# A change to a kernel

A Trainium2 kernel in raw Bass. Each change is traced through the code before it is run; then its result is given, and at the end why.

## The inputs

From the reference program:

~~~python
D_MODEL = 1024
BATCH = 1
SEQ = 512
DEPTH = 1
CHUNK = 64
EPS = 1e-6
RWKV_HEAD = 64
RWKV_HEADS = 8
RWKV_WIDTH = RWKV_HEADS * RWKV_HEAD
DECAY_LORA = 64
ICLR_LORA = 64
GATE_LORA = 128
GN_EPS = 64e-5
MLSTM_HEADS = 4
MLSTM_DK = 64
MLSTM_DV = 128
MLSTM_QK = MLSTM_HEADS * MLSTM_DK
MLSTM_WIDTH = MLSTM_HEADS * MLSTM_DV
CONV_WIDTH = 4
GATE_SOFTCAP = 15.0
MIX_WIDTH = RWKV_WIDTH + MLSTM_WIDTH
RWKV_COLS = 3 * RWKV_WIDTH + DECAY_LORA + ICLR_LORA + GATE_LORA
MLSTM_COLS = 2 * MLSTM_QK + 2 * MLSTM_WIDTH + 2 * MLSTM_HEADS
IN_COLS = RWKV_COLS + MLSTM_COLS
N_GROUPS = 4
EXPERTS_PER_GROUP = 8
N_EXPERTS = N_GROUPS * EXPERTS_PER_GROUP
TOP_K = 2
D_EXPERT = 256
D_CONV = D_MODEL
CONV_WIDTH_2 = 31
SSM_EXPAND = 2
D_INNER = SSM_EXPAND * D_MODEL
HEAD_DIM = 64
N_SSM_HEADS = D_INNER // HEAD_DIM
D_STATE = 128
SSM_CONV_WIDTH = 4
D_XBC = D_INNER + 2 * N_GROUPS * D_STATE
D_FF = ((8 * D_MODEL // 3 + 255) // 256) * 256
NORM_EPS = 1e-6
LN_EPS = 1e-5
def setup_inputs(seed=0):
    out = dict(first_inputs(seed))
    for name, value in second_inputs(seed + 1).items():
        if name != "x":
            out[name + "_2"] = value
    return out
def setup_inputs(seed=0):
    import zlib
    import numpy as np
    out = dict(_drawn_inputs(seed))
    spreads = {}
    factors = {'ada_b': 4.462,
     'mix_norm_w': 7.935,
     'rwkv_w_up': 22.04,
     'rwkv_k_k': 200.0,
     'rwkv_k_a': 4.494,
     'rwkv_gn_w': 64.0,
     'rwkv_gn_b': 200.0,
     'mlstm_conv_b': 200.0,
     'mlstm_i_b': 64.0,
     'mlstm_hn_w': 64.0,
     'ffn_norm_w': 31.816,
     'moe_b_group': 64.0,
     'moe_b_router': 64.0,
     'b_ada_mix_2': 5.571,
     'conv_dw_b_2': 8.0,
     'conv_ln_w_2': 3.976,
     'conv_ln_b_2': 35.732,
     'ssm_conv_b_2': 8.0,
     'd_skip_2': 8.0,
     'ssm_norm_w_2': 3.068,
     'b_ada_ffn_2': 4.781,
     'rwkv_w0': 8.0,
     'mlstm_conv_w': 8.0,
     'mlstm_f_b': 8.0}
    for name, (base, spread) in spreads.items():
        noise = np.random.default_rng([zlib.crc32(name.encode()), seed]).standard_normal(out[name].shape)
        drawn = base * np.exp(spread * noise) if base else spread * noise
        out[name] = __import__('jax').numpy.asarray(drawn.astype(out[name].dtype))
    for name, factor in factors.items():
        out[name] = (out[name] * factor).astype(out[name].dtype)
    return out
~~~

## The kernel

This version passes the check below. Parts that the changes do not touch are left out, as marked.

~~~python
from contextlib import ExitStack
import numpy as np
import concourse.bass as bass
from concourse import mybir
ALU = mybir.AluOpType
ACT = mybir.ActivationFunctionType
F32 = mybir.dt.float32
F32R = mybir.dt.float32r
AX = mybir.AxisListType
P = 128
T = 512
D = 1024
LN_EXP = "natural_log_exp_and_others"
KD = D // P
TT = T // P
RING = 6
MORE = 18
UNIT = 8 * P
# ... lines 19 to 26 left out
CAP = 15.0
# ... lines 28 to 32 left out
CAP_E = 64
# ... lines 34 to 36 left out
F_TILES = 22
# ... lines 38 to 50 left out
COL, NCOL = {}, 0
# ... lines 52 to 74 left out
FIRST = 6
SH_M, SC_M, G_M, SH_F, SC_F, G_F = (8 * i for i in range(6))
SH_2, SC_2, G_2, SH_3, SC_3, G_3 = (48 + 8 * i for i in range(6))
# ... lines 78 to 227 left out
class Steps:
    def __init__(self, engine, semaphore):
        self.engine, self.semaphore, self.count = engine, semaphore, 0
    def mark(self, instruction):
        instruction.then_inc(self.semaphore, 1)
        self.count += 1
    def wait(self):
        self.engine.wait_ge(self.semaphore, self.count)
def two_block_program(nc, x_d, w_d, mod_w_d, c_d, col_d, con_d, sma_d, lora_d, combine_d, h_d, y_d, x_kept_d, out_d):
    with ExitStack() as ctx:
        signals = {}
        def S(name):
            while name in GOES_ON:
                name = GOES_ON[name][0]
            if name not in signals:
                signals[name] = ctx.enter_context(nc.semaphore(name))
            return signals[name]
        def at_count(name, n):
            semaphore = S(name)
            while name in GOES_ON:
                name, before = GOES_ON[name]
                n = n + before
            return semaphore, n
# ... lines 251 to 257 left out
        xT = sb("xT", [P, KD, T])
        hT = sb("hT", [P, KD, T])
# ... lines 260 to 262 left out
        mod = sb("mod", [P, 96])
        late = sb("late", [P, 3, D])
        rstd = sb("rstd", [P, 2, T])
# ... lines 266 to 272 left out
        bank = [ctx.enter_context(nc.psum_tensor(f"bank{b}", [P, T], F32)) for b in range(8)]
        def area(offset, *shape):
            n = int(np.prod(shape))
            assert offset + n <= AW, (offset, n)
            v = arena[:, offset:offset + n]
            if len(shape) == 2:
                v = v.rearrange("p (a b) -> p a b", a=shape[0])
            if len(shape) == 3:
                v = v.rearrange("p (a b c) -> p a b c", a=shape[0], b=shape[1])
            return v
        def column(name, i=0, rows=P):
            return col[0:rows, COL[name] + i:COL[name] + i + 1]
        def constant(name, i=0, n=P, rows=P):
            return con[0:rows, CON[name] + i * n:CON[name] + i * n + n]
        def row_to_all(row, rows, lo=0):
# ... lines 288 to 292 left out
        ident, ones, head_ones = constant("ident"), constant("ones"), constant("head_ones")
# ... lines 294 to 314 left out
        def hi_unit(u):
            if u < OUT_FIRST:
                return hi_ring_1[u % 2][:, :]
            if u < SPLIT_1:
                return hi_out[u % 2][:, :]
            if u < MIX_FIRST + 2:
                return hi_start_2[:, u - MIX_FIRST, :]
            if u < MIX_FIRST + IN_UNITS:
                return hi_in_2[(u - MIX_FIRST) % 3]
            if u < FFN_FIRST:
                return hi_ring_2[:, u % 2, :]
            return hi_ffn[(u - FFN_FIRST) % 3]
# ... lines 327 to 334 left out
        gates_hi_r = ctx.enter_context(nc.sbuf_tensor("gates_hi", [P, 8, 8], F32R))
        ring_r = halves("lo_ring", "ring", 0, RING, UNIT)
# ... lines 337 to 356 left out
        def x_in(t, lo=0, n=T):
            return r_proj[:, t, PAD + lo:PAD + lo + n]
        at = {}
# ... lines 360 to 366 left out
        def m_rows(row, lo=0, n=T):
# ... lines 368 to 448 left out
        def act_mlstm_gates(act, steps):
            act.wait_ge(*at_count("gate_bias", 2))
            for i, row in enumerate((g_row, f_row)):
                act.wait_ge(*at_count("gates_done", i + 1))
                act.activation(m_rows(row), bank[at[("gate", i)]][0:MH, :], ACT.Tanh, bias=m_small[0:MH, i:i + 1],
                               scale=1 / CAP).then_inc(S("gate_raw"), 1)
# ... lines 455 to 602 left out
        sums = area(23656, RW, T)
# ... lines 604 to 636 left out
        def pe_rwkv(pe, mm, flip, take, out_half):
# ... lines 638 to 789 left out
            for c in range(2 * TT):
                tt, half = divmod(c, 2)
# ... lines 792 to 960 left out
        def dve_rwkv(dve, steps, modulate, mod_bias, half_add):
# ... lines 962 to 969 left out
            for n in range(RW):
                dve.tensor_tensor(rate[:, n, :], sums[:, n, :], rate[:, n, :], ALU.subtract).then_inc(S("rate_before"), 1)
            steps.wait()
# ... lines 973 to 975 left out
            steps.wait()
# ... lines 977 to 979 left out
            steps.wait()
# ... lines 981 to 989 left out
            steps.wait()
# ... lines 991 to 1019 left out
            steps.wait()
# ... lines 1021 to 1052 left out
            for c in range(2 * TT):
                tt, half = divmod(c, 2)
# ... lines 1055 to 1085 left out
            steps.wait()
# ... lines 1087 to 1090 left out
        def pool_rwkv(pool, steps, lower_out):
# ... lines 1092 to 1112 left out
            for tt in range(TT - 1):
# ... lines 1114 to 1118 left out
                steps.wait()
# ... lines 1120 to 1181 left out
        def pe_moe(pe, mm, flip, take, unit, freed):
# ... lines 1183 to 1199 left out
            for n in range(2 * TT):
                for i in range(2):
                    half = slice(CAP_E * i, CAP_E * i + CAP_E)
# ... lines 1203 to 1256 left out
        def act_moe(act, steps):
            act.wait_ge(*at_count("norm_ffn_std", 1))
            for i in range(2 * TT):
                tt, half = divmod(i, 2)
                act.wait_ge(*at_count("h_turned", i + 1))
                act.activation(h_tok[:, tt, half * 512:half * 512 + 512], bank[at[("h_tok", i)]][:, :], ACT.Identity,
                               bias=column("zero"), scale=token_rstd[:, tt:tt + 1]).then_inc(S("h_tok"), 1)
# ... lines 1264 to 1267 left out
            act.activation(exp_g[:, :, :], exp_g[:, :, :], ACT.Exp).then_inc(S("group_exp"), 1)
            act.wait_ge(*at_count("second_arg", 1))
            act.activation(tiny[:, 4 * TT:5 * TT], tiny[:, 4 * TT:5 * TT], ACT.Exp).then_inc(S("second_exp"), 1)
# ... lines 1271 to 1276 left out
        def act_dense(act):
# ... lines 1278 to 1280 left out
            act.activation(rstd[:, 1, :], bank[5][:, :], ACT.Copy).then_inc(S("combine_t"), 1)
# ... lines 1282 to 1299 left out
        def dve_moe(dve, steps):
# ... lines 1301 to 1308 left out
            steps.wait()
# ... lines 1310 to 1317 left out
            def step(ins):
                steps.mark(ins)
                steps.wait()
# ... lines 1321 to 1338 left out
            steps.wait()
# ... lines 1340 to 1372 left out
        def dve_dense(dve, pick, w1, w2):
# ... lines 1374 to 1380 left out
            for k in range(KD):
                dve.scalar_tensor_tensor(dense_h[:, k, :], xT[:, k, :], gain[:, k:k + 1], rstd[:, 1, :], ALU.mult, ALU.mult).then_inc(S("dense_h"), 1)
            for k in range(KD):
                dve.wait_ge(*at_count("dense_h", k + 1))
                dve.tensor_scalar(dense_h[:, k, :], dense_h[:, k, :], mod[:, SH_F + k:SH_F + k + 1], None, ALU.add).then_inc(S("dense_h"), 1)
# ... lines 1386 to 1429 left out
        def pe_sparse(pe, mm, flip, weights):
# ... lines 1431 to 1455 left out
            def down(p):
                w = [weights(p, 8 + i) for i in range(4)]
                pe.wait_ge(*at_count("sparse_act", p + 1))
                for half in range(2):
                    if p:
                        pe.wait_ge(*at_count("sparse_y", p * 2 + (half - 1)))
# ... lines 1462 to 1485 left out
        def act_sparse(act):
            def rows_out(p, par):
                for i in range(2):
                    act.wait_ge(*at_count("rows_turned", p * 2 + (i + 1)))
                    for n in range(4):
                        k = 4 * i + n
                        last = act.activation(rows_t[:, par, k * P:k * P + P], bank[i][:, n * P:n * P + P], ACT.Identity,
                                              bias=mod[:, SH_F + k:SH_F + k + 1], scale=gain[:, k:k + 1])
# ... lines 1494 to 1518 left out
            for tt in range(TT):
                act.wait_ge(*at_count(f"picked{tt}", 32))
                act.activation(y_pick[:, 2 * tt, :], y_pick[:, 2 * tt, :], ACT.Identity, bias=column("zero"),
                               scale=choice_w[0][:, tt:tt + 1]).then_inc(S("y_scaled"), 1)
        def dve_sparse(dve):
# ... lines 1524 to 1526 left out
            def rows_back(p, par, stored, units):
                for half in range(2):
                    if half == 0:
                        dve.wait_ge(*at_count("sparse_down", p + 1))
                        if stored is not None:
                            dve.wait_ge(*at_count(f"y_stored{par}", stored))
                    else:
                        dve.wait_ge(*at_count("unit_done", units + at["moe_units"]))
                    dve.tensor_copy(y_rows[:, par, half * 512:half * 512 + 512], bank[4 + half][:, :]).then_inc(S("sparse_y"), 1)
# ... lines 1536 to 1572 left out
        SH = 8
# ... lines 1574 to 1610 left out
        DT, DTW, ACS = range(3)
# ... lines 1612 to 1618 left out
        def pe_mix2(pe, mm, flip, take, project, project_both, norm_added, rotation):
# ... lines 1620 to 1690 left out
            def dt_rows(k):
                hi, lo = h_tiles[k]
# ... lines 1693 to 1711 left out
            mm(out[:, 3 * P:4 * P], ones[0:NE, :], last_rows[0:NE, :]).then_inc(S("ssm_cols_done"), 1)
# ... lines 1713 to 1799 left out
        def act_mix2(act, steps):
# ... lines 1801 to 1806 left out
            def after(*key):
                upper_through(at[("unit",) + key] + 1)
                act.wait_ge(*at_count("unit_done", at[("unit",) + key]))
# ... lines 1810 to 1827 left out
            def xbc_silu(g, *turns):
                for r in turns:
# ... lines 1830 to 1832 left out
                    act.activation(x, x, ACT.Silu, bias=column("ssm_conv_b_2", channel(g, i))).then_inc(S("xbc"), 1)
            def squares(g):
                for j in range(4):
                    act.wait_ge(*at_count("y_gated", 4 * g + j + 1))
                    act.activation(xbc_of[g % 2][:, j, :], y_ssm[:, 4 * g + j, :], ACT.Square).then_inc(S("group_square"), 1)
            def mean_out(g):
# ... lines 1839 to 1841 left out
                act.activation(group_gain, bank[at[("group_sum", g)]][:, :], ACT.Identity, bias=column("eps_norm"), scale=1 / 512).then_inc(S("group_mean"), 1)
            def gain_out(g):
                act.wait_ge(*at_count("group_mean", g + 1))
                steps.mark(act.activation(group_gain, group_gain, ACT.Ln))
                steps.wait()
                act.activation(group_gain, group_gain, ACT.Exp, scale=-0.5).then_inc(S("group_gain"), 1)
# ... lines 1848 to 1852 left out
            def decays(g, j):
# ... lines 1854 to 1856 left out
                for o in range(2):
# ... lines 1858 to 1861 left out
                    for tt in range(TT):
                        last = act.activation(seg[m % 4][:, tt * P:tt * P + P], bank[at[("acs", m)]][:, tt * P:tt * P + P], ACT.Exp,
                                              bias=ssm_col(ACS, tt, g)[:, m % SH:m % SH + 1], scale=-1.0)
# ... lines 1865 to 1868 left out
                act.activation(exp_acs[n % 2], bank[at[("exp_acs", n)]][:, :], ACT.Exp, scale=-1.0).then_inc(S("exp_acs"), 1)
# ... lines 1870 to 1877 left out
            act.activation(a_pos[0:NE, :], column("a_log_2", 0, NE), ACT.Exp).then_inc(S("a_pos"), 1)
            act.wait_ge(*at_count("dt_done", 1))
            act.wait_ge(*at_count("norm_mix2_h", KD))
            act.activation(row_dt[0:NE, :], bank[at[("dt",)]][0:NE, :], ACT.Identity, bias=column("dt_bias_2", 0, NE)).then_inc(S("dt_raw"), 1)
# ... lines 1882 to 1884 left out
            steps.wait()
            steps.mark(act.activation(row_tmp[0:NE, :], row_tmp[0:NE, :], ACT.Exp, scale=-1.0))
            steps.wait()
            act.activation(row_tmp[0:NE, :], row_tmp[0:NE, :], ACT.Ln, bias=column("one", rows=NE)).then_inc(S("dt_log"), 1)
# ... lines 1889 to 1893 left out
            act.activation(row_tmp[0:NE, :], row_tmp[0:NE, :], ACT.Exp).then_inc(S("end_exp"), 1)
# ... lines 1895 to 1902 left out
            act.activation(last_exp[:, :], bank[at[("ssm_cols",)]][:, 3 * P:4 * P], ACT.Exp, scale=-1.0).then_inc(S("ssm_cols"), 1)
# ... lines 1904 to 1945 left out
            for k in range(KD):
                act.wait_ge(*at_count("ln_centred", k + 1))
                act.activation(ln_square[:, k, :], conv_y[:, k, :], ACT.Square).then_inc(S("ln_square"), 1)
# ... lines 1949 to 1955 left out
            act.activation(ln_gain, bank[at[("ln_var",)]][:, :], ACT.Ln, bias=column("eps_ln"), scale=1 / D).then_inc(S("ln_log"), 1)
            act.wait_ge(*at_count("ln_log", 1))
            act.activation(ln_gain, ln_gain, ACT.Exp, scale=-0.5).then_inc(S("ln_std"), 1)
            for k in range(KD):
# ... lines 1960 to 1962 left out
                act.activation(conv_hi_r[:, k, :], conv_y[:, k, :], ACT.Silu, bias=column("conv_ln_b_2", k)).then_inc(S("conv_hi"), 1)
                act.activation(conv_y[:, k, :], conv_y[:, k, :], ACT.Silu, bias=column("conv_ln_b_2", k)).then_inc(S("conv_act"), 1)
# ... lines 1965 to 1978 left out
            act.wait_ge(*at_count("unit_done", at[("unit", "conv_out", KD - 1)]))
# ... lines 1980 to 1987 left out
            for n in range(KD):
                act.wait_ge(*at_count("unit_done", at[("unit", "g_ssm", n)]))
                act.wait_ge(*(at_count("merged", n - 1) if n >= 2 else at_count("y_diag_done", SH * NG)))
                act.activation(sig[n % 2], bank[at[("g_ssm", n)]][:, :], ACT.Sigmoid).then_inc(S("sig"), 1)
                if n == KD - 1:
                    act.dma_start(xT[:, :, :].rearrange("p a b -> p (a b)"), x_kept_d[:, 0:KD * T]).then_inc(S("x_back"), 16)
                    act.dma_start(rstd[:, 0, :], x_kept_d[:, KD * T:]).then_inc(S("x_back"), 16)
# ... lines 1995 to 1998 left out
        def dve_mix2(dve, steps, modulate, mod_bias):
# ... lines 2000 to 2003 left out
            def gate_u(g):
                for i in range(2):
                    u = bank[at[("conv_a", g, i)]]
                    dve.wait_ge(*at_count("conv_gate", 2 * g + i + 1))
                    dve.wait_ge(*at_count("unit_done", at[("unit", "conv_a", g, i)]))
# ... lines 2009 to 2053 left out
            def state_out(g, tt):
                if tt:
# ... lines 2056 to 2058 left out
                    steps.wait()
# ... lines 2060 to 2092 left out
            def merge_conv(n):
                dve.wait_ge(*at_count("sig", n + 1))
                dve.wait_ge(*at_count("unit_done", at[("unit", "conv_out", n)]))
# ... lines 2096 to 2104 left out
            steps.wait()
            steps.mark(dve.tensor_scalar(row_tmp[0:NE, :], row_dt[0:NE, :], a_pos[0:NE, :], None, ALU.mult))
            steps.wait()
            steps.mark(dve.tensor_tensor_scan(row_acs[0:NE, :], constant("reset128", 0, T, NE), row_tmp[0:NE, :], 0.0, ALU.mult, ALU.add))
            steps.wait()
# ... lines 2110 to 2166 left out
            for k in range(KD):
                dve.scalar_tensor_tensor(conv_y[:, k, :], bank[at[("ln_mean",)]][:, :], -1 / D, conv_y[:, k, :], ALU.mult, ALU.add).then_inc(S("ln_centred"), 1)
# ... lines 2169 to 2200 left out
            for n in range(KD):
                dve.wait_ge(*at_count("sig", KD + n + 1))
                dve.wait_ge(*at_count("unit_done", at[("unit", "ssm_out", n)]))
# ... lines 2204 to 2214 left out
            for k in range(KD):
                dve.scalar_tensor_tensor(xT[:, k, :], xT[:, k, :], column("final_norm_w", k), rstd[:, 0, :], ALU.mult, ALU.mult).then_inc(S("kept"), 1)
            dve.wait_ge(*at_count("mod", 5))
            dve.wait_ge(*at_count("kept", KD))
            for n in range(KD):
                dve.wait_ge(*at_count("unit_done", at[("unit", "w_out2", n)]))
                dve.scalar_tensor_tensor(xT[:, n, :], bank[at[("w_out2", n)]][:, :], mod[:, G_2 + n:G_2 + n + 1], xT[:, n, :],
# ... lines 2222 to 2226 left out
                if n > 1:
                    dve_add_squares(dve, "norm_ffn2", n - 1)
        ffn_act = area(0, F_TILES, T)
        ffn_silu = area(11264, 2, T)
# ... lines 2231 to 2248 stand in the diff
                act.activation(ffn_hi_r[:, n, :], ffn_act[:, n, :], ACT.Copy).then_inc(S("ffn_hi"), 1)
            for n in range(F_TILES):
                act.wait_ge(*at_count("unit_done", at[("unit", "ffn_gate", n)]))
                if n >= 2:
# ... lines 2253 to 2257 left out
            upper(F_TILES - 1)
        def dve_ffn2(dve, steps):
# ... lines 2260 to 2262 left out
            for n in range(F_TILES):
                dve.wait_ge(*at_count("ffn_silu", n + 1))
                dve.wait_ge(*at_count("unit_done", at[("unit", "ffn_up", n)]))
                dve.tensor_tensor(ffn_act[:, n, :], ffn_silu[:, n % 2, :], bank[at[("ffn_up", n)]][:, :], ALU.mult).then_inc(S("ffn_act"), 1)
                if n:
# ... lines 2268 to 2279 stand in the diff
            dve.wait_ge(*at_count(name + "_square", k + 1))
            if k > 1:
                dve.wait_ge(*at_count(name + "_added", k - 1))
            dve.tensor_tensor(hT[:, 0, :], hT[:, 0, :], hT[:, k, :], ALU.add).then_inc(S(name + "_added"), 1)
        def act_std(act, steps, name, eps="eps_norm", into=1):
            act.wait_ge(*at_count(name + "_sum", 1))
            steps.mark(act.activation(rstd[:, into, :], bank[at[(name, "sum")]][:, :], ACT.Ln, bias=column(eps), scale=1 / D))
            steps.wait()
            act.activation(rstd[:, into, :], rstd[:, into, :], ACT.Exp, scale=-0.5).then_inc(S(name + "_std"), 1)
        def act_shift(act, name, shift):
            for k in range(KD):
                act.wait_ge(*at_count(name + "_scaled", k + 1))
                act.activation(hT[:, k, :], hT[:, k, :], ACT.Identity, bias=mod[:, shift + k:shift + k + 1]).then_inc(S(name + "_h"), 1)
        def dve_norm(dve, steps, name, weight, scale, weight_2=None, between=None):
            if scale is not None:
                steps.mark(dve.scalar_tensor_tensor(gain[:, :], mod[:, scale:scale + KD], 1.0,
                                                    col[:, COL[weight]:COL[weight] + KD], ALU.add, ALU.mult))
                steps.wait()
            if weight_2 is not None:
                steps.mark(dve.tensor_tensor(gain[:, :], gain[:, :], col[:, COL[weight_2]:COL[weight_2] + KD], ALU.mult))
                steps.wait()
            dve.wait_ge(*at_count(name + "_std", 1))
            for k in range(KD):
                g = gain[:, k:k + 1] if scale is not None else column(weight, k)
                dve.scalar_tensor_tensor(hT[:, k, :], xT[:, k, :], g, rstd[:, 1, :], ALU.mult, ALU.mult).then_inc(
                    S(name + ("_scaled" if scale is not None else "_h")), 1)
                if between is not None and k:
                    between(k - 1)
            if between is not None:
                between(KD - 1)
        def act_shift_split(act, name, shift, upper_r):
            for k in range(KD):
                act.wait_ge(*at_count(name + "_scaled", k + 1))
                act.activation(upper_r[:, k, :], hT[:, k, :], ACT.Identity, bias=mod[:, shift + k:shift + k + 1]).then_inc(S(name + "_hi"), 1)
# ... lines 2314 to 2319 left out
        def act_upper(act, u):
# ... lines 2321 to 2329 left out
            act.activation(hi_unit(u), ring[:, u % RING, :], ACT.Copy).then_inc(S("split_hi"), 1)
        def pool_lower(pool, first, count, before):
            def lower(u, done):
                pool.wait_ge(*at_count("split_hi", done))
                pool.tensor_tensor(ring_r[:, u % RING, :], ring[:, u % RING, :], hi_unit(u).bitcast(F32), ALU.subtract).then_inc(S("split"), 1)
# ... lines 2335 to 2353 left out
        def pool_split(pool, first, count, before, homes=2):
            def split(u, landed, used, done):
                pool.wait_ge(*at_count(f"landed{u % RING}", landed))
                pool.wait_ge(*at_count("unit_done", used))
                hi, w = hi_unit(u), ring[:, u % RING, :]
                pool.tensor_tensor(hi, w, column("zero").broadcast_to([P, UNIT]), ALU.add).then_inc(S("split_hi"), 1)
                pool.wait_ge(*at_count("split_hi", done))
                pool.tensor_tensor(ring_r[:, u % RING, :], w, hi.bitcast(F32), ALU.subtract).then_inc(S("split"), 1)
# ... lines 2362 to 2375 left out
        def _(pe):
            unsplit = [FIRST]
            unit = [0]
            turn = [0]
            freed = [None] * 8
            def mm(out, lhsT, rhs, start=True, stop=True):
                return pe.matmul(out, lhsT, rhs, start=start, stop=stop, skip_group_check=True)
# ... lines 2383 to 2385 left out
            def take(key, freed_by, b=None):
                if b is None:
                    b = turn[0] % rotation[0]
                    turn[0] = (b + 1) % rotation[0]
                if freed[b] is not None:
                    pe.wait_ge(*at_count(*freed[b]))
                freed[b] = freed_by
                at[key] = b
                return bank[b]
            def project_split(key, freed_by, rhs, ready, counts, b=None):
                out = None
                n = len(rhs)
                for u in range(-(-n // 8)):
                    w_hi, w_lo = (w.rearrange("p (k n) -> p k n", k=8) for w in (
                        hi_unit(unit[0]), ring_r[:, unit[0] % RING, :]))
                    unit[0] += 1
                    pe.wait_ge(*at_count("split", unit[0] - unsplit[0]))
                    if out is None:
                        out = take(key, freed_by, b)
                    for k in range(min(8, n - 8 * u)):
                        i = 8 * u + k
                        if counts:
                            pe.wait_ge(*(at_count(ready, counts[i]) if isinstance(counts[i], int) else at_count(*counts[i])))
                        hi, lo = rhs[i]
                        mm(out[:, :], w_hi[:, k, :], hi, i == 0, False)
                        mm(out[:, :], w_lo[:, k, :], hi, False, False)
# ... lines 2412 to 2417 stand in the diff
                    pairs.append([w.rearrange("p (k n) -> p k n", k=8) for w in (hi_unit(unit[0]), ring_r[:, unit[0] % RING, :])])
                    unit[0] += 1
                    at[("unit",) + key] = unit[0]
                pe.wait_ge(*at_count("split", unit[0] - unsplit[0]))
                for key, freed_by, b in keys:
                    outs.append(take(key, freed_by, b))
                for k in range(KD):
# ... lines 2425 to 2427 left out
                    hi, lo = rhs[k]
                    for out, (w_hi, w_lo) in zip(outs, pairs):
                        mm(out[:, :], w_hi[:, k, :], hi, k == 0, False)
                        mm(out[:, :], w_lo[:, k, :], hi, False, False)
                        last = mm(out[:, :], w_hi[:, k, :], lo, False, k == KD - 1)
                        if k == KD - 1:
                            last.then_inc(S("unit_done"), 1)
            def norm_add(name, out, k, by=ones):
                pe.wait_ge(*at_count(name + "_square", k + 1))
                last = mm(out[:, :], by, hT[:, k, :], k == 0, k == KD - 1)
                if k == KD - 1:
                    last.then_inc(S(name + "_sum"), 1)
            def norm_added(name, out):
                pe.wait_ge(*at_count(name + "_added", KD - 2))
                mm(out[:, :], ones, hT[:, 0, :], True, False)
                pe.wait_ge(*at_count(name + "_square", KD))
                mm(out[:, :], ones, hT[:, KD - 1, :], False, True).then_inc(S(name + "_sum"), 1)
# ... lines 2445 to 2448 left out
            def first_units():
                outs = [take(("m", u), ("m_proj", u + 1)) for u in range(FIRST)]
                for k in range(KD):
                    hi, lo = h_tiles[k]
# ... lines 2453 to 2467 left out
            pe.wait_ge(*at_count("ones", 1))
# ... lines 2469 to 2475 left out
            for i in range(2):
                out = take(("gate", i), ("gate_raw", i + 1))
                for k in range(KD):
                    w_hi, w_lo = (w[:, k, 4 * i:4 * i + 4] for w in (gates_hi_r, gates_lo_r))
                    hi, lo = h_tiles[k]
# ... lines 2481 to 2503 left out
            def out_half(part, n, b=None):
                j, odd = divmod(n, 2)
                w_hi, w_lo = (w.rearrange("p (n k m) -> p n k m", n=2, k=4)[:, odd, :, :] for w in (
                    hi_unit(unit[0]), ring_r[:, unit[0] % RING, :]))
                if not odd:
                    pe.wait_ge(*at_count("split", unit[0] + 1 - unsplit[0]))
                out = take(("w_out", part, n), ("x_mix" if part else "x_half", n + 1), b)
                for k in range(4):
# ... lines 2512 to 2514 left out
                    hi, lo = y_tiles[4 * part + k]
# ... lines 2516 to 2526 left out
            pe.wait_ge(*at_count("mod", 4))
# ... lines 2528 to 2537 left out
            for n in range(KD):
                out_half(1, n, (here + n % 4) % 8)
                if n == 0:
                    out = take(("norm_ffn", "sum"), ("norm_ffn_std", 1), (here + 4) % 8)
# ... lines 2542 to 2548 left out
            for tt in range(TT):
                mm(out[:, tt:tt + 1], hT[:, 0, tt * P:tt * P + P], ones[:, 0:1], tt == 0, False)
            pe.wait_ge(*at_count("norm_ffn_square", KD))
            for tt in range(TT):
                last = mm(out[:, tt:tt + 1], hT[:, KD - 1, tt * P:tt * P + P], ones[:, 0:1], False, True)
            last.then_inc(S("norm_ffn_sum"), 1)
            pe_moe(pe, mm, flip, take, unit, freed)
            out = take(("norm_mix2", "sum"), ("norm_mix2_std", 1), 0)
            pe.wait_ge(*at_count("norm_weight", 2))
            for k in range(KD):
                pe.wait_ge(*at_count("norm_out_square", k + 1))
                last = mm(out[:, :], norm_weight[:, k:k + 1].broadcast_to([P, P]), x_square[:, k, :], k == 0, k == KD - 1)
            last.then_inc(S("norm_mix2_sum"), 1)
            at["first_split"] = unit[0]
# ... lines 2563 to 2569 stand in the diff
            def load_mod(i):
                if i < MOD_ARENA:
                    slot, into = i % MOD_RING, mod_ring[:, i % MOD_RING, :]
                    if i >= MOD_RING:
                        sp.wait_ge(*at_count("mod_used", i - MOD_RING + 1))
# ... lines 2575 to 2590 left out
            x_flat = xT[:, :, :].rearrange("p a b -> p (a b)")
            sp.dma_start(silu_c, c_d[0:1, :].broadcast_to([P, D])).then_inc(S("c_landed"), 16)
# ... lines 2593 to 2622 left out
            sp.dma_start(silu_c2, c_d[1:2, :].broadcast_to([P, D])).then_inc(S("c_2_landed"), 16)
# ... lines 2624 to 2687 left out
            for k in range(KD):
                sp.wait_ge(*at_count("x_moe", k + 1))
                sp.dma_start(x_kept_d[:, k * T:k * T + T], xT[:, k, :]).then_inc(S("x_kept"), 16)
# ... lines 2691 to 2697 left out
            for u in range(54):
                load_late(out_units + u)
                if u == 19:
                    sp.wait_ge(*at_count("group_sum_done", NG))
                    sp.dma_start(silu_c, c_d[1:2, :].broadcast_to([P, D])).then_inc(S("c_3_landed"), 16)
# ... lines 2703 to 2710 left out
            with sp.Fori(out_units // RING + 9, rounds) as i:
                for u in range(RING):
                    sp.wait_ge(*at_count("unit_done", (i - 1) * RING + u + 1))
                    sp.dma_start(ring[:, u, :], w_d[i * RING + u]).then_inc(S(f"landed{u}"), 16)
# ... lines 2715 to 2724 stand in the diff
            act.wait_ge(*at_count("c_landed", 16))
            act.activation(silu_c, silu_c, ACT.Silu).then_inc(S("silu_c"), 1)
            act.preload_act_table_set(LN_EXP)
            for k in range(KD):
# ... lines 2729 to 2733 left out
            act_std(act, steps, "norm_mix")
# ... lines 2735 to 2741 left out
            for t in range(M_TILES):
                if t >= FIRST:
                    act_upper(act, t + 2)
                act.wait_ge(*at_count("unit_done", at[("unit", "m", t)]))
# ... lines 2746 to 2748 left out
            def r_tile(t):
                if M_TILES + t + 2 < in_units:
                    act_upper(act, M_TILES + t + 2)
                act.wait_ge(*at_count("unit_done", at[("unit", "r", t)]))
# ... lines 2753 to 2782 left out
            steps.mark(act.activation(token_rstd, bank[at[("norm_ffn", "sum")]][:, 0:TT], ACT.Ln, bias=column("eps_norm"), scale=1 / D))
            steps.wait()
            act.activation(token_rstd, token_rstd, ACT.Exp, scale=-0.5).then_inc(S("norm_ffn_std"), 1)
            act_moe(act, steps)
            for k in range(KD):
                act.wait_ge(*at_count("x_moe", k + 1))
                act.activation(x_square[:, k, :], xT[:, k, :], ACT.Square).then_inc(S("norm_out_square"), 1)
            act_std(act, steps, "norm_mix2", "eps_square")
            act.wait_ge(*at_count("x_kept", 16 * KD))
            act_shift_split(act, "norm_mix2", SH_2, mix_h_hi_r)
            act_std(act, steps, "norm_out", into=0)
            act.wait_ge(*at_count("norm_out_std", 1))
            act.dma_start(x_kept_d[:, KD * T:], rstd[:, 0, :]).then_inc(S("kept_stored"), 16)
            act_mix2(act, steps)
            for k in range(KD):
                act.wait_ge(*at_count("x_mix2", k + 1))
                act_square(act, "norm_ffn2", k)
# ... lines 2800 to 2809 stand in the diff
            def modulate(lo, hi):
                for i in range(lo, hi):
                    if i < MOD_ARENA:
                        slot, landed, w = i % MOD_RING, 16 * (i // MOD_RING + 1), mod_ring[:, i % MOD_RING, :]
                    elif i < MOD_LATE:
# ... lines 2815 to 2824 left out
                    dve.scalar_tensor_tensor(w, w, 1.0, silu_c2 if 48 <= i < MOD_OUT else silu_c, ALU.mult, ALU.mult, accum_out=mod[:, mod_column(i):mod_column(i) + 1]).then_inc(S("mod_used"), 1)
            def mod_bias(lo, hi):
                dve.wait_ge(*at_count("mod_used", hi))
                dve.tensor_tensor(mod[:, lo:hi], mod[:, lo:hi], col[:, COL["ada_b"] + lo:COL["ada_b"] + hi], ALU.add).then_inc(S("mod"), 1)
            def early_gain(k):
                dve.wait_ge(*at_count("mod_used", 2 * k + 2))
                both = slice(SH_M + k, SC_M + k + 1, SC_M - SH_M)
                bias = slice(COL["ada_b"] + SH_M + k, COL["ada_b"] + SC_M + k + 1, SC_M - SH_M)
                steps.mark(dve.tensor_tensor(mod[:, both], mod[:, both], col[:, bias], ALU.add))
                steps.wait()
# ... lines 2835 to 2842 left out
            for k in range(KD):
                steps.wait()
                dve.scalar_tensor_tensor(hT[:, k, :], xT[:, k, :], gain[:, k:k + 1], rstd[:, 1, :], ALU.mult, ALU.mult).then_inc(S("norm_mix_scaled"), 1)
# ... lines 2846 to 2850 left out
            dve.engine_nop().then_inc(S("mod"), 1)
# ... lines 2852 to 2884 left out
            def half_add(part, n):
                if part == 0 and n == 0:
                    dve.wait_ge(*at_count("mod", 2))
# ... lines 2888 to 2890 left out
                else:
                    dve.wait_ge(*at_count("unit_done", at[("unit", "w_out", part, n)]))
                if part:
                    dve.wait_ge(*at_count("x_half", n + 1))
                dve.scalar_tensor_tensor(xT[:, n, :], bank[at[("w_out", part, n)]][:, :], mod[:, G_M + n:G_M + n + 1], xT[:, n, :],
                                         ALU.mult, ALU.add).then_inc(S("x_mix" if part else "x_half"), 1)
            dve_rwkv(dve, steps, modulate, mod_bias, half_add)
            dve.wait_ge(*at_count("mod", 4))
            steps.mark(dve.scalar_tensor_tensor(gain[:, :], mod[:, SC_F:SC_F + KD], 1.0, col[:, COL["ffn_norm_w"]:COL["ffn_norm_w"] + KD], ALU.add, ALU.mult))
            steps.wait()
# ... lines 2901 to 2906 left out
            for n in range(KD):
                half_add(1, n)
                if n > 1:
                    dve_add_squares(dve, "norm_ffn", n - 1)
            dve_moe(dve, steps)
            dve.wait_ge(*at_count("x_moe", KD))
            dve_norm(dve, steps, "norm_mix2", "norm_mix_w_2", SC_2, weight_2="final_norm_w", between=lambda k: dve_lower(dve, "norm_mix2", SH_2, mix_h_hi_r, k))
            dve_mix2(dve, steps, modulate, mod_bias)
# ... lines 2915 to 2922 stand in the diff
            pool.memset(early_ones, 1.0).then_inc(S("ones"), 1)
            pool_lower(pool, FIRST, M_TILES + R_TILES - FIRST, FIRST)
            def lower_out(j):
                u = OUT_FIRST + j
                pool.wait_ge(*at_count("split_hi", u + 1))
                pool.tensor_tensor(ring_r[:, u % RING, :], ring[:, u % RING, :], hi_unit(u).bitcast(F32), ALU.subtract).then_inc(S("split"), 1)
# ... lines 2929 to 2949 left out
def weight_stream(a):
    w_in, w2 = a["w_in"][0], a["w_in_2"][0]
    parts = [_units(w_in, slice(1792, 1792 + 1536)), _units(w_in, slice(0, 1792))]
# ... lines 2953 to 3039 left out
def lora_array(a):
    up = np.concatenate([a["rwkv_w_up"][0], a["rwkv_a_up"][0]], axis=0)
    return np.ascontiguousarray(np.concatenate([up, a["rwkv_g_up"][0]], axis=1))
def kernel(**inputs):
    import concourse.bacc as _bacc
    from concourse.bass_utils import run_bass_kernel_spmd as _run
    a = {k: np.asarray(v) for k, v in inputs.items()}
    arrays = {
        "x_dram": np.ascontiguousarray(a["x"][0].reshape(T, KD, P).transpose(2, 1, 0).reshape(P, KD * T)),
        "weights_dram": weight_stream(a),
        "mod_weights_dram": modulation_weights(a),
        "c_dram": np.concatenate([a["c"].reshape(1, D), a["c_2"].reshape(1, D)]),
# ... lines 3052 to 3058 left out
    out = nc.dram_tensor("out_dram", (P, KD * T), F32, kind="ExternalOutput").ap()
    combine = nc.dram_tensor("combine_dram", (NE, T), F32, kind="Internal").ap()
    h_rows = nc.dram_tensor("h_dram", (T, D), F32, kind="Internal").ap()
    y_rows = nc.dram_tensor("y_dram", (2 * T, D), F32, kind="Internal").ap()
    x_kept = nc.dram_tensor("x_kept_dram", (P, (KD + 1) * T), F32, kind="Internal").ap()
# ... lines 3064 to 3067 stand in the diff
~~~

## The check

Each version is built for the chip and then run in the instruction-level simulator with its race detector on. The run must end, and the outputs must be finite and agree with the reference within bounds. A version can fail by a data race, a semaphore race, a deadlock, NaN or inf, wrong values, a read of memory that it has not written, or a refusal by the build. The simulator fills memory that was never written with NaN and refuses most reads of bytes that still belong to an earlier tile. The race detector takes semaphore waits and drains, with what follows from them, as order. Queue order serves between TensorE's matmuls and transposes, except in the row-tile case below; on another engine it does not order a compute instruction's write after an earlier compute instruction's read, whatever the distance. It also counts as data races, when nothing orders them, two engines on one PSUM bank and 32-partition quadrant, reads included; two matmuls from different row tiles of one tiling mode into one bank and quadrant; and two Pool instructions in which different Q7 cores both read or both write the same 16 partitions, the cores being counted from each operand's start partition. A wait on an engine's compute instruction covers its earlier compute instructions. Most reads of SBUF or PSUM bytes last written under another tensor's name are refused, padding included.

## Change 1, to the kernel above

~~~diff
--- before.py
+++ after.py
@@ -2231,18 +2231,38 @@
         ffn_act_r = halves("ffn_act_lo", "arena", 0, F_TILES, T)
         ffn_hi_r = halves("ffn_act_hi", "arena", 12288, F_TILES, T)
         ffn_h_hi_r = halves("ffn_h_hi", "arena", 23552, KD, T)
-        def pe_ffn2(pe, mm, take, project, project_both, norm_added):
+        HALVES = [slice(0, T // 2), slice(T // 2, T)]
+        out_h = area(23552, 2, KD, T // 2)
+        def pe_ffn2(pe, mm, take, project, project_both, project_halves):
             h_tiles = [(ffn_h_hi_r[:, k, :], hT_r[:, k, :]) for k in range(KD)]
             project_both([(("ffn_gate", 0), ("ffn_silu", 1), None), (("ffn_up", 0), ("ffn_act", 1), None)], h_tiles, "norm_ffn2_h")
             for n in range(1, F_TILES):
                 project(("ffn_gate", n), ("ffn_silu", n + 1), h_tiles, None, None)
                 project(("ffn_up", n), ("ffn_act", n + 1), h_tiles, None, None)
             act_tiles = [(ffn_hi_r[:, k, :], ffn_act_r[:, k, :]) for k in range(F_TILES)]
-            for n in range(KD):
+            for n in range(KD - 1):
                 project(("ffn_down", n), ("x_ffn2", n + 1), act_tiles, "ffn_lo", list(range(1, F_TILES + 1)) if n == 0 else None)
-                if n == 0:
-                    out = take(("norm_out2", "sum"), ("norm_out2_std", 1))
-            norm_added("norm_out2", out)
+            outs = [take(("norm_out2", "sum", half), ("norm_out2_std", half + 1)) for half in range(2)]
+            def sums(half, k):
+                t = HALVES[half]
+                pe.wait_ge(*(at_count("norm_out2_square", KD + half) if k else at_count("norm_out2_added", KD - 2)))
+                last = mm(outs[half][:, t], ones, hT[:, k, t], k == 0, k > 0)
+                if k:
+                    last.then_inc(S("norm_out2_sum"), 1)
+            ys, parts = project_halves(("ffn_down", KD - 1), ("x_ffn2", KD + 1), act_tiles)
+            for half in range(2):
+                t = HALVES[half]
+                for i, (w_hi, w_lo, hi, lo) in enumerate(parts):
+                    if half and i == 6:
+                        sums(0, 0)
+                    if half and i == 12:
+                        sums(0, KD - 1)
+                    mm(ys[half][:, t], w_hi, hi[:, t], i == 0, False)
+                    mm(ys[half][:, t], w_lo, hi[:, t], False, False)
+                    last = mm(ys[half][:, t], w_hi, lo[:, t], False, i == F_TILES - 1)
+                last.then_inc(S("unit_done"), 1 + half)
+            sums(1, 0)
+            sums(1, KD - 1)
         def act_ffn2(act, steps):
             def upper(n):
                 act.wait_ge(*at_count("ffn_act", n + 1))
@@ -2268,12 +2288,27 @@
                     lower(n - 1)
             lower(F_TILES - 1)
             dve.wait_ge(*at_count("mod", 6))
-            for n in range(KD):
+            for n in range(KD - 1):
                 dve.wait_ge(*at_count("unit_done", at[("unit", "ffn_down", n)]))
                 dve.scalar_tensor_tensor(xT[:, n, :], bank[at[("ffn_down", n)]][:, :], mod[:, G_3 + n:G_3 + n + 1], xT[:, n, :],
                                          ALU.mult, ALU.add).then_inc(S("x_ffn2"), 1)
-                if n > 1:
-                    dve_add_squares(dve, "norm_out2", n - 1)
+                if n:
+                    dve_add_squares(dve, "norm_out2", n)
+            def last_x(half):
+                n, t = KD - 1, HALVES[half]
+                dve.wait_ge(*at_count("unit_done", at[("unit", "ffn_down", n)] - 2 + 2 * half))
+                dve.scalar_tensor_tensor(xT[:, n, t], bank[at[("ffn_down", n, half)]][:, t], mod[:, G_3 + n:G_3 + n + 1], xT[:, n, t],
+                                         ALU.mult, ALU.add).then_inc(S("x_ffn2"), 1)
+            def out_rows(half):
+                t = HALVES[half]
+                dve.wait_ge(*at_count("norm_out2_std", half + 1))
+                for k in range(KD):
+                    dve.scalar_tensor_tensor(out_h[:, half, k, :], xT[:, k, t], column("final_norm_w_2", k), rstd[:, 1, t],
+                                             ALU.mult, ALU.mult).then_inc(S("norm_out2_h"), 1)
+            last_x(0)
+            out_rows(0)
+            last_x(1)
+            out_rows(1)
         def act_square(act, name, k):
             act.activation(hT[:, k, :], xT[:, k, :], ACT.Square).then_inc(S(name + "_square"), 1)
         def dve_add_squares(dve, name, k):
@@ -2412,6 +2447,17 @@
                         last = mm(out[:, :], w_hi[:, k, :], lo, False, i == n - 1)
                     last.then_inc(S("unit_done"), 1)
                 at[("unit",) + key] = unit[0]
+            def project_halves(key, freed_by, rhs):
+                parts = []
+                for i, (hi, lo) in enumerate(rhs):
+                    if i % 8 == 0:
+                        w_hi, w_lo = (w.rearrange("p (k n) -> p k n", k=8) for w in (
+                            hi_unit(unit[0]), ring_r[:, unit[0] % RING, :]))
+                        unit[0] += 1
+                    parts.append((w_hi[:, i % 8, :], w_lo[:, i % 8, :], hi, lo))
+                pe.wait_ge(*at_count("split", unit[0] - unsplit[0]))
+                at[("unit",) + key] = unit[0]
+                return [take(key + (half,), freed_by) for half in range(2)], parts
             def project_both(keys, rhs, ready, beside=None):
                 outs, pairs = [], []
                 for key, freed_by, b in keys:
@@ -2563,7 +2609,7 @@
             unsplit[0] = unit[0] - (SPLIT_1 - FIRST)
             rotation[0] = 6
             pe_mix2(pe, mm, flip, take, project_split, project_both, norm_added, rotation)
-            pe_ffn2(pe, mm, take, project_split, project_both, norm_added)
+            pe_ffn2(pe, mm, take, project_split, project_both, project_halves)
             at["splits"] = unit[0] - at["first_split"]
         @block.sync
         def _(sp):
@@ -2715,10 +2761,12 @@
             for u in range(total % RING):
                 sp.wait_ge(*at_count("unit_done", (rounds - 1) * RING + u + 1))
                 sp.dma_start(ring[:, u, :], w_d[rounds * RING + u]).then_inc(S(f"landed{u}"), 16)
-            for k in range(KD):
-                sp.wait_ge(*at_count("norm_out2_h", k + 1))
-                sp.dma_start(out_d[:, k * T:k * T + T], hT[:, k, :]).then_inc(S("stored"), 16)
-            sp.wait_ge(*at_count("stored", 16 * KD))
+            stores = [(0, 0, 4), (0, 4, 8), (1, 0, 4), (1, 4, 6), (1, 6, 8)]
+            for half, lo, hi in stores:
+                sp.wait_ge(*at_count("norm_out2_h", KD * half + hi))
+                to = (KD * half + lo) * (T // 2)
+                sp.dma_start(out_d[:, to:to + (hi - lo) * (T // 2)], out_h[:, half, lo:hi, :].rearrange("p k t -> p (k t)")).then_inc(S("stored"), 16)
+            sp.wait_ge(*at_count("stored", 16 * len(stores)))
         @block.scalar
         def _(act):
             steps = Steps(act, S("scalar_step"))
@@ -2800,10 +2848,16 @@
             act_std(act, steps, "norm_ffn2")
             act_shift_split(act, "norm_ffn2", SH_3, ffn_h_hi_r)
             act_ffn2(act, steps)
-            for k in range(KD):
+            for k in range(KD - 1):
                 act.wait_ge(*at_count("x_ffn2", k + 1))
                 act_square(act, "norm_out2", k)
-            act_std(act, steps, "norm_out2")
+            for half, t in enumerate(HALVES):
+                act.wait_ge(*at_count("x_ffn2", KD + half))
+                act.activation(hT[:, KD - 1, t], xT[:, KD - 1, t], ACT.Square).then_inc(S("norm_out2_square"), 1)
+                act.wait_ge(*at_count("norm_out2_sum", half + 1))
+                steps.mark(act.activation(rstd[:, 1, t], bank[at[("norm_out2", "sum", half)]][:, t], ACT.Ln, bias=column("eps_norm"), scale=1 / D))
+                steps.wait()
+                act.activation(rstd[:, 1, t], rstd[:, 1, t], ACT.Exp, scale=-0.5).then_inc(S("norm_out2_std"), 1)
         @block.vector
         def _(dve):
             steps = Steps(dve, S("vector_step"))
@@ -2915,8 +2969,6 @@
             dve.wait_ge(*at_count("x_mix2", KD))
             dve_norm(dve, steps, "norm_ffn2", "norm_ffn_w_2", SC_3, between=lambda k: dve_lower(dve, "norm_ffn2", SH_3, ffn_h_hi_r, k))
             dve_ffn2(dve, steps)
-            dve.wait_ge(*at_count("x_ffn2", KD))
-            dve_norm(dve, steps, "norm_out2", "final_norm_w_2", None)
         @block.gpsimd
         def _(pool):
             pool.memset(m_proj[:, :, 0:PAD], 0.0).then_inc(S("pads"), 1)
@@ -3064,4 +3116,4 @@
     two_block_program(nc, *args, combine, h_rows, y_rows, x_kept, out)
     r = _run(nc, [arrays], core_ids=[0])
     y = r.results[0]["out_dram"]
-    return np.ascontiguousarray(np.asarray(y).reshape(P, KD, T).transpose(2, 1, 0)).reshape(1, T, D)
+    return np.ascontiguousarray(np.asarray(y).reshape(P, 2, KD, T // 2).transpose(1, 3, 2, 0)).reshape(1, T, D)
~~~

### Trace

1. Hunks, in order.
- Hunk 1: `HALVES`, and `out_h = area(23552, 2, KD, T // 2)` in the arena. `pe_ffn2` runs seven whole `ffn_down` projections, takes two sum banks, then does the eighth projection in two 256-column halves with the sums mixed in. `unit_done` rises by `1 + half`.
- Hunk 2: `dve_ffn2` loops n = 0..6 and adds squares for n = 1..6, then `last_x`, `out_rows`.
- Hunk 3: `project_halves`.
- Hunk 4: the call site.
- Hunk 5: SP stores from `out_h`, five DMAs on `stored`.
- Hunk 6: ACT squares, Ln and Exp by halves.
- Hunk 7: the old final `dve_norm` and its wait go.
- Hunk 8: the host reshape.

2. Units of the last projection. F_TILES = 22, so `i % 8 == 0` at i = 0, 8, 16 gives three units. Call the count afterwards U, so `at[("unit","ffn_down",7)]` = U. `project_split` increments `unit_done` once per unit, so it stands at U-3 before this block. Half 0 adds 1 (U-2) and half 1 adds 2 (U). `last_x(0)` waits for U - 2 + 0 and `last_x(1)` for U. Both are met by the right increment, all from PE in order.

3. Can three units be held at once? `hi_unit` gives `hi_ffn[(u - FFN_FIRST) % 3]`, three homes, and `ring_r` has six. Units U-3, U-2, U-1 therefore use three different high homes and three different low slots. Refilling the home of unit U-1 needs unit U-4, the last of `ffn_down` 6, done: count U-3, reached before this block. Were the split called with two homes, it would wait for U-2 while PE waits for that split, which would hang. The call is in a left-out line; `pool_split` takes `homes`, and three homes are what the buffer holds. The SP tail waits at most for total - 6, so it never needs the delayed increments.

4. PSUM banks. The rotation is not printed at this point, but the old code fixes it. It took `("norm_out2","sum")` just after `ffn_down` 0, then seven more banks. With a rotation of 7 or less one of those seven would wait for `norm_out2_std`, which comes only after them. So the rotation is 8. From start s, `ffn_down` 0..6 are s..s+6, the sums are s+7 and s, and the halves are s+1 and s+2. The frees waited for are the previous user of s+7, then `x_ffn2` 1, 2, 3; the DVE reaches the latter three from units already finished. All four new banks differ.

5. Can a start flag wipe another group? `mm(ys[half][:, t], w_hi, hi[:, t], i == 0, False)` clears its whole bank's bits (the Trainium skill's PSUM page), but `ys[0]`, `ys[1]`, `outs[0]`, `outs[1]` are separate banks with one group each. DVE reads `ys[0]` while PE writes `ys[1]` and `outs[0]`, and ACT reads `outs[0]` while PE writes `ys[1]` or `outs[1]`; none share a bank.

6. Matmul inputs. `project_halves` has no wait for activations. `ffn_down` 0 waited on `ffn_lo` up to 22, and later TensorE work follows it. Its `split` wait covers all three units. F32R slices of 256 columns pair with F32R weights; `sums` uses F32 `ones` and F32 `hT`, as `norm_added` does.

7. Squares and sum. DVE at n = 1: `x_ffn2` reaches 2, then `dve_add_squares(1)` waits `norm_out2_square` 2, which ACT gives after `x_ffn2` 2. n = 4 waits square 5 and added 3. n = 6 waits square 7 and added 5, leaving added = 6. `sums(0, 0)` waits `KD - 2` = 6. `hT[:, 0, :]` then holds squares 0..6 and `hT[:, 7, t]` supplies the last.

8. Is there a cycle in the tail? PE finishes half 0 (U-2). DVE `last_x(0)` makes `x_ffn2` 8. ACT squares half 0, making square 8. PE in half 1 at i = 6 needs added 6, and at i = 12 needs `KD + 0` = 8. It raises sum to 1; ACT does Ln and Exp, std 1; DVE runs `out_rows(0)`. PE ends half 1 without needing that, giving U. `last_x(1)` makes `x_ffn2` 9, ACT makes square 9, `sums(1, KD - 1)` waits for 9, sum 2, std 2, `out_rows(1)`. Each wait leans only on earlier items.

9. Same-engine reads on DVE and ACT. The Trainium skill's VectorE page says a DVE read after write needs a semaphore. `out_rows(0)` reads `xT[:, 7, 0:256]` behind std 1, which follows ACT's wait on `x_ffn2` 8, so the write is complete. `out_rows(1)` is behind 9 the same way. On ACT, Exp after Ln has `steps.mark` and `steps.wait()`. ACT's write of `hT[:, 7, 256:512]` and PE's read of `hT[:, 7, 0:256]` are disjoint, as are the halves of `rstd[:, 1]`. ACT overwrites the old `rstd[:, 1]` only after an `x_ffn2` wait, which covers the DVE's older reads.

10. `out_h` over `ffn_h_hi`. 2·8·256 = 4096 words at 23552 is the span of `ffn_h_hi_r` (KD·T = 4096); `ffn_hi_r` ends at 12288 + 11264 = 23552, so it is untouched. The last PE read of `ffn_h_hi_r` was in the gate and up projections. DVE writes after a `unit_done` wait far later on PE, and those matmuls themselves waited for `norm_ffn2_h`, which covers the lowering's reads. The SP reads bytes written under the arena's own name. `area` asserts against AW, whose value is not printed; `halves` already places `ffn_h_hi` in that arena span.

11. Stores. Waits are 4, 8, 12, 14, 16 against sixteen `norm_out2_h` increments. Destinations start at 0, 1024, 2048, 3072, 3584 and the last ends at 4096 = KD·T. The final wait is 80 = five times 16. The host view (P, 2, KD, 256) transposed by (1, 3, 2, 0) gives token, then k·128 + p, as before.

12. `then_inc(S("unit_done"), 1 + half)` adds 2 on a matmul. The Trainium skill's overview says compute semaphores increment by 1. Whether a builder refuses 2 is not shown; DMA uses 16 through the same call. It remains a small open risk. Changed totals such as `x_ffn2` 9 and `norm_out2_square` 9 would matter only if a later name in `GOES_ON` followed them; these are the last stages, and the table is left out.

13. Operands: `last_x` has one PSUM input; `scalar_tensor_tensor` inputs all start at partition 0. The removed `dve_norm` had no reader other than the SP loop, which now reads `out_h`.

14. Weighing: no fault is found in the printed lines. The riskiest new access is holding three split units together, closed by `return hi_ffn[(u - FFN_FIRST) % 3]`; the next is the overwrite at 23552, closed by `last_x`'s wait on `unit_done`. The residue is the unseen `homes` argument and the increment of 2. The forecast is a pass.

Verdict before the run: it passes the check (chance of passing: 83 in 100).

### Result

The version passed the check. It also gave the right result on a Trainium2 chip.

## Why change 1 passed

A near version failed with a data race:

~~~text
PsumBankConflict: PSUM bank conflict (core 0): DVE READ(bank3) and the earlier PE WRITE(bank3) both use PSUM bank 3, partitions 0-31, and nothing orders them: the earlier instruction is PE instruction #8178 and engine DVE is only synchronized with PE instructions through #8160.
Prior Instruction I-11599 :  PE Matmult out=[dt.float32@bank3_set+256:[[512, 128], [1, 256]]] in=[dt.float32r@ffn_act_lo_86_set+2816:[[11264, 128], [1, 256]], dt.float32r@hi_ring_2_51_set+1664:[[2048, 128], [1, 128]]] start_tensor_calc=False stop_tensor_calc=False tile_size=(128, 128) tile_position=(0, 0) 
[cut]
~~~

From that version to this one (the hunks that bear on the fault; one other is left out):

~~~diff
--- before.py
+++ after.py
@@ -2243,25 +2243,25 @@
             for n in range(KD - 1):
                 project(("ffn_down", n), ("x_ffn2", n + 1), act_tiles, "ffn_lo", list(range(1, F_TILES + 1)) if n == 0 else None)
-                if n == 0:
-                    out = take(("norm_out2", "sum"), ("norm_out2_std", 2))
-            def sums(half, last_one):
+            outs = [take(("norm_out2", "sum", half), ("norm_out2_std", half + 1)) for half in range(2)]
+            def sums(half, k):
                 t = HALVES[half]
-                pe.wait_ge(*at_count("norm_out2_square", KD + half))
-                last = mm(out[:, t], ones, hT[:, KD - 1, t], False, last_one)
-                last.then_inc(S("norm_out2_sum"), 1)
-            y, parts = project_halves(("ffn_down", KD - 1), ("x_ffn2", KD + 1), act_tiles)
+                pe.wait_ge(*(at_count("norm_out2_square", KD + half) if k else at_count("norm_out2_added", KD - 2)))
+                last = mm(outs[half][:, t], ones, hT[:, k, t], k == 0, k > 0)
+                if k:
+                    last.then_inc(S("norm_out2_sum"), 1)
+            ys, parts = project_halves(("ffn_down", KD - 1), ("x_ffn2", KD + 1), act_tiles)
             for half in range(2):
+                t = HALVES[half]
                 for i, (w_hi, w_lo, hi, lo) in enumerate(parts):
                     if half and i == 6:
-                        pe.wait_ge(*at_count("norm_out2_added", KD - 2))
-                        mm(out[:, :], ones, hT[:, 0, :], True, False)
+                        sums(0, 0)
                     if half and i == 12:
-                        sums(0, False)
-                    t = HALVES[half]
-                    mm(y[:, t], w_hi, hi[:, t], half == 0 and i == 0, False)
-                    mm(y[:, t], w_lo, hi[:, t], False, False)
-                    last = mm(y[:, t], w_hi, lo[:, t], False, half == 1 and i == F_TILES - 1)
+                        sums(0, KD - 1)
+                    mm(ys[half][:, t], w_hi, hi[:, t], i == 0, False)
+                    mm(ys[half][:, t], w_lo, hi[:, t], False, False)
+                    last = mm(ys[half][:, t], w_hi, lo[:, t], False, i == F_TILES - 1)
                 last.then_inc(S("unit_done"), 1 + half)
-            sums(1, True)
+            sums(1, 0)
+            sums(1, KD - 1)
         def act_ffn2(act, steps):
             def upper(n):
@@ -2298,5 +2298,5 @@
                 n, t = KD - 1, HALVES[half]
                 dve.wait_ge(*at_count("unit_done", at[("unit", "ffn_down", n)] - 2 + 2 * half))
-                dve.scalar_tensor_tensor(xT[:, n, t], bank[at[("ffn_down", n)]][:, t], mod[:, G_3 + n:G_3 + n + 1], xT[:, n, t],
+                dve.scalar_tensor_tensor(xT[:, n, t], bank[at[("ffn_down", n, half)]][:, t], mod[:, G_3 + n:G_3 + n + 1], xT[:, n, t],
                                          ALU.mult, ALU.add).then_inc(S("x_ffn2"), 1)
             def out_rows(half):
@@ -2457,7 +2457,6 @@
                     parts.append((w_hi[:, i % 8, :], w_lo[:, i % 8, :], hi, lo))
                 pe.wait_ge(*at_count("split", unit[0] - unsplit[0]))
-                out = take(key, freed_by)
                 at[("unit",) + key] = unit[0]
-                return out, parts
+                return [take(key + (half,), freed_by) for half in range(2)], parts
             def project_both(keys, rhs, ready, beside=None):
                 outs, pairs = [], []
~~~

The easiest place to break was the last projection: DVE reads half 0's product while PE still computes half 1. `return [take(key + (half,), freed_by) for half in range(2)], parts` gives each half its own bank, and `last_x` reads `bank[at[("ffn_down", n, half)]]`.

The near version had one `out = take(key, freed_by)` and wrote `y[:, t]` for both halves. Its message shows this: PE writes `bank3_set+256`, 256 columns, with moving operand offset 2816 = 5·512 + 256, so tile i = 5 of half 1. DVE is ordered only through #8160, and 8178 - 8160 = 18 = six tiles of three matmuls. Likely the reader is `last_x(0)`, whose `unit_done` wait covers half 0 only; the cut message prints no DVE instruction.

The rule, from the check and the Trainium skill's PSUM page, is that two engines conflict on one bank and quadrant even at disjoint columns.

The sum got two banks as well. `sums(1, 0)` waits only for `norm_out2_added`, so with a single sum bank nothing would order it after ACT's Ln of half 0 (not run). In the near version `sums(1, True)` waited for square `KD + half`, which ACT issues after that Ln.

The trace in hindsight. The forecast was right. Step 5 decided it: it set DVE's read of `ys[0]` and ACT's read of `outs[0]` beside PE's concurrent writes and found separate banks; step 4 showed that the four banks differ. 

Step 4's rotation of 8 was inferred from the passing code's takes. Step 3 left the `homes` argument open, and step 10 the value of AW. Step 14 ranked the three held units above the bank sharing, though the near run failed on the latter.

The result settles the open doubts: the three splits do not hang, `out_h` fits, and `then_inc` of 2 on a matmul is accepted by the build and ran correctly on the chip.

To carry over. When one matmul result is split by columns so that another engine starts on the first part early, check that each part has its own PSUM bank, or that waits order PE's later write after that engine's read, for products and sums alike; when nothing orders them, accesses to disjoint columns of one bank still collide.
